# A change to a kernel

A Trainium2 kernel in raw Bass. Each change is traced through the code before it is run; then its result is given, and at the end why.

## The inputs

From the reference program:

~~~python
D_MODEL = 1024
BATCH = 1
SEQ = 256
DEPTH = 2
N_MIXERS = 2
N_EVEN = (DEPTH + 1) // 2
N_ODD = DEPTH // 2
NORM_EPS = 1e-6
RWKV_HEAD_DIM = 64
RWKV_HEADS = D_MODEL // RWKV_HEAD_DIM
LORA_DECAY = 64
LORA_AAA = 64
LORA_MV = 32
LORA_GATE = 160
LNX_EPS = 64e-5
N_SHIFT_MIX = 6
S5_GROUP = 16
S5_GROUPS = D_MODEL // S5_GROUP
S5_STATE = 64
S5_DT_MIN = 1e-3
S5_DT_MAX = 1e-1
S5_EIG_MAX = -1e-4
D_FF = 2816
N_EXPERTS = 8
TOP_K = 2
D_EXPERT = 3584
MOE_BLOCK = 256
kernel_name = 'rwkv7_s5_moe_hybrid'
~~~

The reference program's inputs, by name, type and shape:

~~~text
x: float32 [1, 256, 1024]
norm_mix: float32 [2, 1024]
norm_ffn: float32 [2, 1024]
final_norm: float32 [1024]
rwkv_mu: float32 [1, 6, 1024]
rwkv_w_rkv: float32 [1, 3, 1024, 1024]
rwkv_w0: float32 [1, 1024]
rwkv_w1: float32 [1, 1024, 64]
rwkv_w2: float32 [1, 64, 1024]
rwkv_a0: float32 [1, 1024]
rwkv_a1: float32 [1, 1024, 64]
rwkv_a2: float32 [1, 64, 1024]
rwkv_g1: float32 [1, 1024, 160]
rwkv_g2: float32 [1, 160, 1024]
rwkv_k_k: float32 [1, 1024]
rwkv_k_a: float32 [1, 1024]
rwkv_r_k: float32 [1, 16, 64]
rwkv_lnx_w: float32 [1, 1024]
rwkv_lnx_b: float32 [1, 1024]
rwkv_w_o: float32 [1, 1024, 1024]
rwkv_v0: float32 [0, 1024]
rwkv_v1: float32 [0, 1024, 32]
rwkv_v2: float32 [0, 32, 1024]
s5_lam_re: float32 [1, 64, 64]
s5_lam_im: float32 [1, 64, 64]
s5_log_step: float32 [1, 64]
s5_b_re: float32 [1, 64, 64, 16]
s5_b_im: float32 [1, 64, 64, 16]
s5_c_re: float32 [1, 64, 16, 64]
s5_c_im: float32 [1, 64, 16, 64]
s5_d: float32 [1, 1024]
s5_w_glu: float32 [1, 1024, 2048]
s5_b_glu: float32 [1, 2048]
ffn_gate: float32 [1, 1024, 2816]
ffn_up: float32 [1, 1024, 2816]
ffn_down: float32 [1, 2816, 1024]
moe_router: float32 [1, 1024, 8]
moe_gate: float32 [1, 8, 1024, 3584]
moe_up: float32 [1, 8, 1024, 3584]
moe_down: float32 [1, 8, 3584, 1024]
~~~

## The kernel

This version passes the check below. Parts that the changes do not touch are left out, as marked.

~~~python
from contextlib import ExitStack
import math
import numpy as np
import concourse.bass as bass
from concourse import mybir
F32 = mybir.dt.float32
I32 = mybir.dt.int32
U32 = mybir.dt.uint32
ALU = mybir.AluOpType
ACT = mybir.ActivationFunctionType
F32R = mybir.dt.float32r
AX_X = mybir.AxisListType.X
P = 128
D = 1024
T = 256
KC = D // P
HEADS, HD = 16, 64
FF, FE, NEXP = 2816, 3584, 8
STATES = 64
CH = 64
# ... lines 21 to 31 left out
STEP = 4
NQ = 4
CHUNKS = T // STEP
# ... lines 35 to 37 left out
STRIPS = SLOTS // 32
GROUPS = FM * STRIPS // 4
RA, RB = 7, 7
# ... lines 41 to 56 left out
def shape_constants():
# ... lines 58 to 60 left out
    own, u = s % CH, np.arange(CH)[None, :]
# ... lines 62 to 64 left out
    c[:, C_M2:C_M2 + CH] = own < u
    c[:, C_M2 + CH:C_M2 + 2 * CH] = own <= u
    c[:, C_EYE:C_EYE + CH] = own == u
    for l in range(LEVELS):
        b = 2 ** l
        c[:, C_LVL + l * CH:C_LVL + (l + 1) * CH] = (own // (2 * b) == u // (2 * b)) & (own // b % 2 == 0) & (u // b % 2 == 1)
# ... lines 71 to 79 left out
def build(nc, xT, prm_d, con_d, wsq, wffn, wglu, wmoe, lora1_d, lora2_d, s5p_d, s5b_d, s5c_d, rout_d, out_d):
    with ExitStack() as ctx:
# ... lines 82 to 89 left out
        def S(name):
            if name not in names:
                names[name] = ctx.enter_context(nc.semaphore(name))
            return names[name]
# ... lines 94 to 162 left out
        COS = at("COS", [P, 2 * NQ, T], F32, r(0))
        SIN = at("SIN", [P, 2 * NQ, T], F32, r(8))
# ... lines 165 to 167 left out
        CW = at("CW", [P, STEP + 1, 2, 32, 32], F32, r(16))
        BK2 = at("BK2", [P, 2, 32, 32], F32, r(56))
        BK = [CW[:, STEP], CW[:, 0], BK2[:, :, :, :]]
        MAG = at("MAG", [P, 2 * NQ, T], F32, r(16))
        BBT = [at(f"BBT{n}", [P, 2, KC, P], F32, r(o)) for n, o in enumerate((80, 104, 96, 56))]
        TAP = [at(f"TAP{n}", [P, 4, STEP, 32], F32, off=80 * 1024 + o * 4) for n, o in enumerate((C_RST, C_M2))]
        PQ = at("PQ", [P, NQ, 2, T], F32, 0)
# ... lines 175 to 180 left out
        HN = at("HN", [P, KC, T], F32, r(64))
# ... lines 182 to 193 left out
        S5T = at("S5T", [P, 21, 32], F32, off=r(112) * 1024 + 384)
# ... lines 195 to 218 left out
        PS = ctx.enter_context(nc.psum_tensor("PS", [P, 8, 512], F32))
        ident, ones = CON[:, C_ID:C_ID + P], CON[:, C_ONE:C_ONE + P]
        head_ones = CON[:, C_HEAD:C_HEAD + P]
        def prm(name, j=None):
            o = PARAMS.index(name) * KC
            if j is None:
                return PRM[:, o:o + KC].unsqueeze(2).to_broadcast([P, KC, T])
            return PRM[:, o + j:o + j + 1]
        def half(bank, h):
            return PS[:, bank, h * T:(h + 1) * T]
# ... lines 229 to 248 left out
        strip = lambda q: slice(32 * q, 32 * q + 32)
        ROUNDS = {4: (0, 0), 5: (0, 2), 6: (None, 0), 8: (1, 0), 9: (1, 2), 10: (2, 0), 11: (2, 2), 12: (3, 0), 13: (3, 2)}
        TURNED = (0, 6, 10, 14)
# ... lines 252 to 256 left out
        SPREAD_BANK = {0: 3, 1: 3, 2: 4, 4: 0}
# ... lines 258 to 261 left out
        def spread_scale(n, chunks):
            first = SPREAD_BANK[n]
            return PS[:, first:first + 4, 0:QT].unsqueeze(1).to_broadcast([P, chunks, 4, QT])
# ... lines 265 to 274 left out
        def _(sp):
# ... lines 276 to 278 left out
            def load(n, src):
                dest, landed, _ = item(n)
                sp.dma_start(dest[:, 0:src.shape[1]], src).then_inc(landed, 16)
# ... lines 282 to 303 left out
            sp.wait_ge(S("bu_ps"), 2 * NQ)
# ... lines 305 to 312 left out
            def load_block(b, ex, first=False):
                for p in range(NP + LAG):
                    if p < NP:
                        if p >= RA:
                            sp.wait_ge(S("m_gu"), pair_done(b, p - RA))
                        elif not first:
                            sp.wait_ge(S("m_gu"), pair_done(b - 1, p - RA + NP))
                        elif p >= 3:
                            sp.wait_ge(S("glu_used"), 2 * (p - 3) + 1)
                        load_a(b, p, ex)
                    if p >= LAG:
                        for i in (2 * (p - LAG), 2 * (p - LAG) + 1):
                            if not first or i >= RB:
                                sp.wait_ge(S("m_used"), b * FM + i - RB + 1)
                            elif i == RB - 1:
                                sp.wait_ge(S("glu_used"), NGLU)
                            load_b(b, i, ex)
            sp.wait_ge(S("yq_ps"), KC)
# ... lines 331 to 337 left out
            for g in range(NG):
                pair = slice(2 * g, 2 * g + 2)
                sp.wait_ge(S("n_out"), 24 + 2 * (g + 1))
                sp.dma_start(out_d[:, pair, :], HN[:, pair, :]).then_inc(S("out_sent"), 16)
            sp.wait_ge(S("out_sent"), 16 * NG)
        @block.scalar
        def _(act):
            def square(n, sq, chunks):
                act.activation(flat(sq[:, chunks, :]), flat(HT[:, chunks, :]), ACT.Square).then_inc(S("sq"), 1)
# ... lines 347 to 360 left out
            def project_out(m, part, dest):
                act.wait_ge(S("used"), 4 * m + part + 1)
                act.activation(flat(dest[:, 2 * part:2 * part + 2, :]), PS[:, part % 2, :], ACT.Copy)\
                   .then_inc(S("sq_out"), 1)
            def sigmoids(n):
                act.wait_ge(S("lora2_mm"), n + 1)
                for dest, name, bank in ((SG, "w0", 4), (AG, "a0", 6)):
                    for j in range(4 * n, 4 * n + 4):
                        act.activation(dest[:, j, :], half(bank + j % 4 // 2, j % 2), ACT.Sigmoid, bias=prm(name, j))\
# ... lines 370 to 379 left out
            def input_high(dest, src, ready):
                act.wait_ge(S("mixed"), ready)
                for h in halves:
                    act.activation(flat(dest[:, h, :]), flat(src[:, h, :]), ACT.Copy).then_inc(S("x_hi"), 1)
# ... lines 384 to 425 left out
            for g in range(NG):
                pair = slice(2 * g, 2 * g + 2)
                for n, dest in enumerate((VT, KT, BT)):
                    act.wait_ge(S("t_ps"), 4 * g + n + 1)
                    act.activation(dest[:, pair, :, :].rearrange("p a b c -> p (a b c)"), PS[:, 4 + n, :], ACT.Copy)\
# ... lines 431 to 492 left out
            for n in range(4):
                pair = slice(2 * n, 2 * n + 2)
                act.wait_ge(S("n_out"), 8 + 2 * (n + 1))
# ... lines 496 to 500 left out
            act.activation(S5T[:, 1, :], S5P[:, 2, :], ACT.Exp).then_inc(S("p_act"), 1)
            act.wait_ge(S("p_dve"), 1)
            act.activation(S5T[:, 4, :], S5T[:, 2, :], ACT.Tanh, scale=0.5).then_inc(S("p_act"), 1)
            act.wait_ge(S("p_dve"), 2)
            act.activation(S5T[:, 10, :], S5T[:, 8, :], ACT.Sin, scale=TWO_PI / 2).then_inc(S("p_act"), 1)
            act.activation(S5T[:, 13, :], S5T[:, 8, :], ACT.Sin, scale=TWO_PI).then_inc(S("p_act"), 1)
            def expand(dest, src, m, scale=1.0):
                for h in range(2):
                    own = slice(h * STATES, (h + 1) * STATES)
                    act.activation(dest[own, m, :, 16 * h:16 * h + 16], src[own, m, :, :], ACT.Copy, scale=scale)\
                       .then_inc(S("blk"), 1)
            def turned_back(k, n):
# ... lines 513 to 515 left out
                act.activation(flat(BBT[k][:, n // 2, n % 2 * 4:n % 2 * 4 + 4, :]), PS[:, 3, :], ACT.Copy).then_inc(S("bt_sb"), 1)
# ... lines 517 to 527 left out
            def between(t):
# ... lines 529 to 537 left out
                if t in (2, 7, 8, 10):
                    dest, src, ready = {2: (0, 1, 2), 7: (1, 2, 12), 8: (2, 1, 14), 10: (1, 2, 16)}[t]
# ... lines 540 to 542 left out
                    elif t == 10:
                        act.wait_ge(S("bt_ps"), TURNED[1] + 4)
                    for m in range(2):
                        expand(BK[dest], BD[src], m)
                if t == 9:
                    act.wait_ge(S("bb"), 10)
                    act.wait_ge(S("bt_ps"), 6)
                    expand(CW[:, STEP], CD[0], 0)
                    expand(CW[:, STEP], CD[0], 1, -1.0)
                if t in (16, 20):
                    n = (16, 20).index(t)
                    part = slice(NQ * n, NQ * n + NQ)
                    act.wait_ge(S("table"), NQ * (n + 1))
                    for x in (SIN, COS):
                        act.activation(flat(x[:, part, :]), flat(x[:, part, :]), ACT.Sin, scale=TWO_PI).then_inc(S("trig"), 1)
# ... lines 558 to 577 left out
            for c in range(0, KC, 2):
                act.wait_ge(S("yq_ps"), c + 2)
                act.activation(flat(HN[:, c:c + 2, :]), PS[:, c // 2, :], ACT.Gelu_apprx_tanh).then_inc(S("s_y"), 1)
# ... lines 581 to 604 left out
            def out_high(blocks):
                act.wait_ge(S("m_used"), blocks * FM)
                act.activation(OH[:, 0:768], flat(PS[:, 2:4, :])[0:SLOTS, 0:768], ACT.Copy, scale=GSL[:, 0:1]).then_inc(S("o_hi"), 1)
                for n in range(STRIPS):
                    act.activation(OQ[strip(n), :], flat(PS[:, 2:4, :])[96:128, n * 256:(n + 1) * 256], ACT.Copy).then_inc(S("o_q"), 1)
                act.wait_ge(S("o_q"), blocks * STRIPS)
                act.activation(OH[:, 768:D], OQ[:, :], ACT.Copy, scale=GSL[:, 0:1]).then_inc(S("o_hi"), 1)
            def steps(b, first, last):
                for g in range(GROUPS):
# ... lines 614 to 617 left out
                    if g == 1 and not first:
# ... lines 619 to 642 left out
        def _(pe):
            def keep_busy(count, bank, square=ident):
                for n in range(count):
                    pe.matmul(PS[:, bank, 0:P], square, square, start=True, stop=True)
            def norm_part(n, sq, part, start, stop, per=1):
                pe.wait_ge(S("sq"), (0, 2, 6, 10, 17)[n] + part + 1)
                one = ONE0[:, :] if n == 0 else ones
                for k in range(part * per, part * per + per):
                    for q in range(4):
                        mm = pe.matmul(PS[32 * q:32 * q + 32, SUM_BANK[n], 0:QT], one[:, 0:32], sq[:, k, q * QT:(q + 1) * QT],
                                       start=start and k == 0, stop=stop and k == KC - 1, skip_group_check=True)
# ... lines 654 to 701 left out
            def lora_out(n):
                for j in range(4 * n, 4 * n + 4):
                    for rows, bank in ((slice(0, 64), 4), (slice(64, 128), 6)):
                        mm = pe.matmul(half(bank + j % 4 // 2, j % 2), LORA2[rows, 0, j * P:(j + 1) * P], TL[rows, :],
# ... lines 706 to 709 left out
            for k in range(KC):
                pe.wait_ge(S("mixed"), k + 1)
                for part in range(2):
                    for h in range(2):
                        mm = pe.matmul(half(part, h), item(part)[0][:, h * D + k * P:h * D + (k + 1) * P], XK[:, k, :],
                                       start=k == 0 and h == 0, stop=k == KC - 1, skip_group_check=True)
# ... lines 716 to 721 left out
            for k in range(KC):
                for x, cols in ((XW, slice(0, 64)), (XA, slice(64, 128))):
                    mm = pe.matmul(PS[cols, 2, 0:T], LORA1[:, k, cols], x[:, k, :], start=k == 0, stop=k == KC - 1,
                                   skip_group_check=True)
# ... lines 726 to 735 left out
            def head_sums(src, bank, done):
                for j in range(KC):
                    mm = pe.matmul(half(bank + j // 2, j % 2), head_ones, src[:, j, :], start=True, stop=True)
                mm.then_inc(S(done), 1)
            quarter = lambda n: slice(32 * n, 32 * n + 32)
            def head_sum(j, src, bank):
                cols = slice(C_HSEL + 32 * (j % 2), C_HSEL + 32 * (j % 2) + 32)
                return pe.matmul(PS[quarter(j // 2), bank, 0:T], CON[:, cols], src[:, j, :], start=j % 2 == 0, stop=j % 2 == 1,
                                 skip_group_check=True)
            def spread(j, bank):
                cols = slice(C_SPR + P * (j % 2), C_SPR + P * (j % 2) + P)
                return pe.matmul(half(bank, j % 2), CON[quarter(j // 2), cols], NV[quarter(j // 2), :], start=True, stop=True)
# ... lines 748 to 791 left out
                            cols = (2 * jj + c2) * P
                            tr = pe.transpose(PS[:, 4 + n, cols:cols + P], src[:, 2 * g + jj, c2 * P:(c2 + 1) * P], ident)
                    tr.then_inc(S("t_ps"), 1)
                if g > 0:
                    pe.wait_ge(S("t_sb"), 4 * (g - 1) + 4)
                for jj in range(2):
                    for c2 in range(2):
                        cols = (2 * jj + c2) * P
                        tr = pe.transpose(PS[:, 7, cols:cols + P], flat(AR[:, 2 * g + jj, c2, 0, :, :]), ident)
                tr.then_inc(S("t_ps"), 1)
            def from_keys(g):
                if g >= 2:
                    pe.wait_ge(S("pv_sb"), g - 1)
                for jj, c2, hh in units:
                    n = unit_of(jj, 2 * c2, hh)
                    for odd in range(2):
                        mm = pe.matmul(PS[rows[1 - odd], g % 2, n * CH:(n + 1) * CH], MK[rows[odd], 0, g, n, :],
# ... lines 809 to 818 stand in the diff
                                       ident[rows[odd], rows[odd]], start=True, stop=True)
                mm.then_inc(S("x_ps"), 1)
            def left(l, g):
                m = 4 * (l - 1) + g
                pe.wait_ge(S("lt"), 4 * l + g + 1)
                pe.wait_ge(S("x_sb"), 4 * (l - 1) + g + 1)
                if m >= 2:
                    pe.wait_ge(S("y_sb"), m - 1)
                for n in range(8):
                    for odd in range(2):
                        mm = pe.matmul(PS[rows[1 - odd], m % 2, n * CH:(n + 1) * CH], LT[l % 2][rows[odd], g, n, :],
                                       XI[rows[odd], g, n, :], start=True, stop=True)
                mm.then_inc(S("y_ps"), 1)
            def both(l, g):
                n0 = 4 * l + g
                bank = 2 + 2 * (n0 % 2)
                pe.wait_ge(S("y_sb"), 4 * (l - 1) + g + 1)
                pe.wait_ge(S("z_sb"), z_done(n0 - 2))
                if l < LEVELS - 1:
                    pe.wait_ge(S("x_sb"), n0 - 1)
                for n in range(8):
                    for odd in range(2):
                        other = rows[1 - odd]
                        y, z = YS[other, g, n, :], ZI[other, g, n, :]
                        if l < LEVELS - 1:
                            mx = pe.matmul(PS[rows[odd], bank, n * CH:(n + 1) * CH], z, y, start=True, stop=True)
                        mz = pe.matmul(PS[other, bank + 1, n * CH:(n + 1) * CH], y, z, start=True, stop=True)
# ... lines 846 to 860 left out
            def into_states(g):
# ... lines 862 to 866 left out
                for c in range(3):
                    tok, c2 = rows[c % 2], c // 2
                    for jj in range(2):
                        for hh in range(2):
                            j, n, hc = 2 * g + jj, unit_of(jj, c, hh), slice(hh * HD, (hh + 1) * HD)
                            out = PS[rows[hh], 5 + c, j * CH:(j + 1) * CH]
                            pe.matmul(out, BT[tok, j, c2, hc], ug[tok, g % 2, n, 0, :], start=j == 0, stop=False,
                                      skip_group_check=True)
                            mm = pe.matmul(out, KT[tok, j, c2, hc], VT[tok, j, c2, hc], start=False, stop=True,
                                           skip_group_check=True)
# ... lines 877 to 881 left out
                for jj in range(2):
                    for c in (1, 2, 3):
                        for hh in range(2):
                            j, n, tok, bank = 2 * g + jj, unit_of(jj, c, hh), rows[c % 2], 2 + (c + 1) % 2
                            if c < 3:
                                pe.matmul(PS[rows[hh], bank, jj * CH:(jj + 1) * CH], ug[tok, g % 2, n, 1, :],
                                          BT[tok, j, c // 2, hh * HD:(hh + 1) * HD], start=True, stop=True)
                            cols = P + (jj if c == 2 else 2 * jj + c // 2) * CH
                            mm = pe.matmul(PS[rows[hh], bank, cols:cols + CH], ug[tok, g % 2, n, 1, :], MB[tok, 1, g, n, :],
                                           start=True, stop=True)
                mm.then_inc(S("g_ps"), 1)
            def chain_state(c):
# ... lines 894 to 896 left out
                for j in range(KC):
                    for hh in range(2):
                        mm = pe.matmul(PS[rows[hh], 5 + c, j * CH:(j + 1) * CH], GB[rows[hh], c - 1, j, :], SS[rows[hh], c - 1, j, :],
                                       start=False, stop=True, skip_group_check=True)
                mm.then_inc(S("c_ps"), 1)
            def own_outputs(g, odd):
                if odd:
                    pe.wait_ge(S("own"), g + 1)
                elif g == 0:
                    pe.wait_ge(S("x_sb"), 4 * (LEVELS - 1))
                elif g == 1:
                    pe.wait_ge(S("ug_act"), NG)
                elif g == 2:
# ... lines 910 to 913 left out
                for jj in range(2):
                    for c2 in range(2):
                        for hh in range(2):
# ... lines 917 to 919 left out
                            pe.matmul(out, VT[tok, j, c2, hc], MK[tok, 1, g, n, :], start=jj == 0 and c == 0, stop=False,
                                      skip_group_check=True)
                            mm = pe.matmul(out, PA[g // 2][tok, g % 2, n, 0, :], MB[tok, 1, g, n, :], start=False, stop=c == 0,
                                           skip_group_check=True)
                mm.then_inc(S("own_odd" if odd else "own"), 1)
# ... lines 925 to 935 left out
            def outputs_of_state(c):
# ... lines 937 to 939 left out
                for g in range(NG):
                    for jj in range(2):
                        for hh in range(2):
                            j = 2 * g + jj
                            out = PS[rows[hh], Y_BANK[g], jj * T + c * CH:jj * T + (c + 1) * CH]
                            mm = pe.matmul(out, SS[rows[hh], c - 1, j, :], RGS[rows[hh], j, RG_AT[c], :], start=False, stop=True,
                                           skip_group_check=True)
# ... lines 947 to 1011 left out
            for k in range(KC):
                if k % 2 == 0:
                    pe.wait_ge(S("yg"), k // 2 + 1)
                for h in range(2):
                    mm = pe.matmul(half(W_BANK[0], h), w[:, h * D + k * P:h * D + (k + 1) * P], T1[:, k, :],
                                   start=k == 0 and h == 0, stop=k == KC - 1, skip_group_check=True)
# ... lines 1018 to 1034 left out
            def three(out, w, first, xh, xl, k_count, start, stop):
                mm = None
                for k in range(k_count):
                    cols = slice(first + k * P, first + (k + 1) * P)
                    wh, wl = WHI[:, w, cols], WLO[:, w, cols]
                    for n, (a, b) in enumerate(((wh, xh(k)), (wh, xl(k)), (wl, xh(k)))):
                        mm = pe.matmul(out, a, b, start=start and k == 0 and n == 0,
                                       stop=stop and k == k_count - 1 and n == 2, skip_group_check=True)
# ... lines 1043 to 1067 left out
            def turn_round(k, n):
                done = TURNED[k] + n
                pe.wait_ge(S("blk"), (8, 24, 28, 36)[k])
                if done > 0:
                    pe.wait_ge(S("bt_sb"), done)
                for c in range(4):
                    first = 4 * (n % 2 * 4 + c)
                    tr = pe.transpose(PS[:, 3, c * P:(c + 1) * P], flat(BK[(0, 1, 2, 1)[k]][:, n // 2, first:first + 4, :]), ident)
                tr.then_inc(S("bt_ps"), 1)
            def tap_round(n):
                pe.wait_ge(S("blk"), 20)
                pe.wait_ge(S("bt_sb"), 4 + n)
                for c in range(4):
                    for m in range(2):
                        for q in range(NQ):
                            j = 4 * (4 * n + c) + q
                            mm = pe.matmul(PS[32 * q:32 * q + 32, 3, c * P:(c + 1) * P], BK[0][:, m, j, :], CW[:, 0:STEP, m, j, :],
                                           start=m == 0, stop=m == 1, skip_group_check=True)
                mm.then_inc(S("bt_ps"), 1)
            def prepare(t, x):
                if t in ROUNDS:
                    k, n = ROUNDS[t]
                    if k is None:
                        tap_round(n + x)
                    else:
                        turn_round(k, n + x)
            for t in range(NFFN):
                ffn_gate_up(t)
                prepare(t, 0)
                if t >= 1:
                    ffn_down(t - 1)
                prepare(t, 1)
            ffn_down(NFFN - 1)
            for g in range(NG):
                norm_part(2, SQ2, g, g == 0, g == NG - 1, 2)
                keep_busy((0, 1, 1, 7)[g], 1)
            spread_rows(2)
            keep_busy(3, 1)
            by_step = lambda x: x.rearrange("p (n i) -> p n i", i=STEP)
            def drive(part):
                for cc in range(4):
                    c = 4 * part + cc
                    if part == 0 or cc == 0:
                        pe.wait_ge(S("n_out"), 16 + (c + 1 if part == 0 else KC))
# ... lines 1112 to 1126 stand in the diff
                            pe.matmul(out[:, :, d:STEP], TAP[c // 4][strip(q), c % 4, d, :],
# ... lines 1128 to 1142 stand in the diff
                for h in range(2):
                    for k in chunks:
                        if t == 0 and h == 0:
                            pe.wait_ge(S("s_y"), k // 2 + 1)
                        mm = pe.matmul(half(4 + t % 4, h), GLUW[:, t, h * D + k * P:h * D + (k + 1) * P], HN[:, k, :],
                                       start=first and h == 0 and k == chunks[0], stop=k == KC - 1, skip_group_check=True)
                return mm
            def route_part(k):
                if k == 0:
                    pe.wait_ge(S("rout_in"), 16)
                pe.wait_ge(S("hg"), k + 1)
                for b in range(2):
                    mm = pe.matmul(PS[:, 0, 8 * b:8 * b + 8], HG[:, k, b * P:(b + 1) * P], ROUT[:, k, :],
                                   start=k == 0 and b == 0, stop=k == KC - 1, skip_group_check=True)
                return mm
            def square_part(k):
                if k < KC - 1:
                    pe.wait_ge(S("sq"), 10 + k + 1)
                else:
                    pe.wait_ge(S("hg"), NGLU + 1)
                for b in range(2):
                    mm = pe.matmul(PS[:, 3, b:b + 1], SQG[:, k, b * P:(b + 1) * P], ones[:, 0:1],
                                   start=k == 0 and b == 0, stop=k == KC - 1, skip_group_check=True)
                return mm
            pe.wait_ge(S("bt_sb"), 18)
            pe.wait_ge(S("n_var"), SUMMED[2])
            drive(0)
            drive(1)
            pe.wait_ge(S("taps"), 2)
            taps(0)
            taps(1)
            read_out(0)
            for t in range(4):
                pe.wait_ge(*glu_in(t))
                pe.wait_ge(S("s_lin"), NQ + t + 1)
                glu_part(t, range(0, 4), True)
            read_out(1)
            for t in range(NGLU):
                if t < 4:
                    mm = glu_part(t, range(4, 8), False)
                else:
                    pe.wait_ge(*glu_in(t))
                    pe.wait_ge(S("g_mul"), t - 3)
                    mm = glu_part(t, range(8), True)
                mm.then_inc(S("glu_used"), 1)
                if t > 0:
                    route_part(t - 1)
                    square_part(t - 1)
            def turn_tokens(b, chunks):
                for k in chunks:
# ... lines 1193 to 1203 left out
            pe.matmul(PS[:, 7, 0:16].rearrange("p (b e) -> p b e", b=2), cum, RT[:, :, 5, 0:8], start=True, stop=True,
                      skip_group_check=True)
            pe.matmul(PS[:, 7, 8:16], ones, m0, start=False, stop=True, skip_group_check=True).then_inc(S("logits"), 1)
            pe.matmul(PS[:, 0, 32:40], ones, m0, start=True, stop=False)
            pe.matmul(PS[:, 0, 32:40], ones, m1, start=False, stop=True).then_inc(S("logits"), 1)
            def gate_up(b, g):
# ... lines 1210 to 1212 left out
                for k in range(KC):
                    for a in range(4):
                        e, s = divmod(4 * r + a, STRIPS)
                        mm = pe.matmul(PS[strip(a), GU_BANK[r], 0:T], XGT[:, k, strip(s)],
                                       EXA[(2 * quad + e // 2) % RA][:, e % 2, k * T:(k + 1) * T], start=k == 0, stop=k == KC - 1,
                                       tile_position=(0, 32 * a), skip_group_check=True)
                mm.then_inc(S("m_gu"), 1)
            def down_region(i, r, start, stop):
                for a in range(4):
                    quarter, s = (r, a) if a < STRIPS else (STRIPS, r)
                    mm = pe.matmul(PS[strip(a), 2 + r // 2, r % 2 * 256:(r % 2 + 1) * 256],
                                   MHT[:, i % RB * SLOTS + 32 * s:i % RB * SLOTS + 32 * s + 32],
                                   EXB[i % RB][:, quarter * 256:(quarter + 1) * 256], start=start and r != 1, stop=stop,
                                   tile_position=(0, 32 * a), skip_group_check=True)
# ... lines 1227 to 1237 left out
            def gather(b):
                pe.wait_ge(S("sel"), 3 * b + 2)
                for k in range(KC):
                    for n in range(2):
                        for a in range(4):
                            first = k * P + 32 * a
                            mm = pe.matmul(PS[strip(a), 5 + k // 4, k % 4 * SLOTS:(k % 4 + 1) * SLOTS], XTOK[:, n, first:first + 32],
                                           SEL[:, n, :], start=n == 0, stop=n == 1, tile_position=(0, 32 * a), skip_group_check=True)
                mm.then_inc(S("xg_ps"), 1)
            def slots_back(b):
# ... lines 1248 to 1250 left out
                for n in range(2):
                    mm = pe.matmul(PS[0:SLOTS, 7, T:T + 1], SEL[:, n, :], GCOL[:, n, :], start=n == 0, stop=n == 1,
                                   skip_group_check=True)
# ... lines 1254 to 1262 left out
            def block(b, first, last):
                pe.wait_ge(S("xg_act"), 1 if first else b + 1)
                for g in range(GROUPS):
                    gate_up(b, g)
                    if g >= 2:
                        if g == 2 and not first:
# ... lines 1269 to 1271 left out
                        if g == 3 and not first:
                            scatter(b, 1)
                    elif not first:
# ... lines 1275 to 1279 left out
                    if g == GROUPS - 4 and not last:
                        if not first:
# ... lines 1282 to 1318 left out
        def _(dve):
# ... lines 1320 to 1339 left out
            for g in range(NG):
                pair = slice(2 * g, 2 * g + 2)
                dve.wait_ge(S("x_gain"), 2 * g + 2)
                tt(by_quarter(HNP[:, pair, 1:T + 1]), by_quarter(HNP[:, pair, 1:T + 1]), spread_scale(0, 2), ALU.mult)\
                    .then_inc(S("n_out"), 2)
                dve.wait_ge(S("n_out"), 2 * g + 2)
# ... lines 1346 to 1350 left out
            def mix(m, dest):
                for j in range(KC):
                    stt(dest[:, j, :], XX[:, j, :], prm(f"mu{m}", j), HNP[:, j, 1:T + 1], ALU.mult, ALU.add)\
# ... lines 1354 to 1362 left out
            def gated(g):
# ... lines 1364 to 1367 left out
                tt(GG[:, pair, :], gate, gain.unsqueeze(2).to_broadcast([P, 2, T]), ALU.mult).then_inc(S("gated"), 1)
# ... lines 1369 to 1381 left out
            def input_low(dest, src, high, first):
                for n, h in enumerate(halves):
                    dve.wait_ge(S("x_hi"), first + n + 1)
                    tt(flat(dest[:, h, :]), flat(src[:, h, :]), flat(high[:, h, :]).bitcast(F32), ALU.subtract)\
# ... lines 1386 to 1426 left out
            for g in range(NG):
                pair = slice(2 * g, 2 * g + 2)
                tokens = lambda x: x[:, pair, :].rearrange(by_chunk, t=CH)
                own = lambda x, odd: x[:, pair, :].rearrange("p u (c e t) -> p u c e t", e=2, t=CH)[:, :, :, odd, :]
                last = WC[:, pair, :].rearrange("p u c -> p (u c)").unsqueeze(2).to_broadcast([P, 8, CH])
# ... lines 1432 to 1434 left out
                for odd in range(2):
                    stt(AR[:, pair, :, 0, 1 - odd, :], own(KK, odd), -1.0, own(SG, odd), ALU.mult, ALU.mult).then_inc(S("hat_part"), 1)
                    tt(AR[:, pair, :, 1, 1 - odd, :], own(RR, odd), own(WD, odd), ALU.mult).then_inc(S("hat_part"), 1)
# ... lines 1438 to 1442 left out
            dve.wait_ge(S("kk_ps"), 3)
            for g in range(NG):
                pair = slice(2 * g, 2 * g + 2)
                dve.wait_ge(S("sq_out"), 9 + g)
                tt(flat(T3[:, pair, :]), PS[:, 4 + g, :], flat(VV[:, pair, :]), ALU.mult).then_inc(S("kk"), 1)
            causal = CON[:, C_M2:C_M2 + 2 * CH].rearrange("p (k t) -> p k t", k=2).unsqueeze(1).to_broadcast([P, 4, 2, CH])
            eye = CON[:, C_EYE:C_EYE + CH].unsqueeze(1).to_broadcast([P, 8, CH])
            eights = lambda bank: PS[:, bank, :].rearrange("p (a b) -> p a b", b=CH)
            dve.wait_ge(S("used"), 12)
            for g in range(NG):
                for n, dest in enumerate((MB, MK)):
                    dve.wait_ge(S("m_ps"), 2 * g + n + 1)
                    for hh in range(2):
                        tt(dest[:, :, g, hh::2, :].rearrange("p k u t -> p u k t"),
                           PS[:, 2 * n + hh, :].rearrange("p (u k t) -> p u k t", u=4, k=2), causal, ALU.mult).then_inc(S("m_sb"), 1)
            dve.wait_ge(S("kk"), 8)
# ... lines 1459 to 1465 stand in the diff
                        own, other = slice(odd * CH, odd * CH + CH), slice(CH - odd * CH, P - odd * CH)
                        tt(ZI[other, g], eye[own], LT[0][own, g], ALU.add).then_inc(S("z_sb"), 1)
                if l < LEVELS - 1:
                    dve.wait_ge(S("x_ps"), n0 + 1)
                    tt(XI[:, g], eye if l == 0 else XI[:, g], eights(bank), ALU.add).then_inc(S("x_sb"), 1)
                if l > 0:
                    dve.wait_ge(S("z_ps"), n0 - 3)
                    dve.wait_ge(S("z_sb"), z_done(n0 - 4))
                    tt(ZI[:, g], ZI[:, g], eights(bank + 1), ALU.add).then_inc(S("z_sb"), 1)
                if n0 in (9, 13, 17, 21):
                    gated((n0 - 9) // 4)
            dve.wait_ge(S("dw"), 2)
            for g in range(NG):
                pair = slice(2 * g, 2 * g + 2)
                dve.wait_ge(S("ug_ps"), g + 1)
                dve.tensor_copy(PA[g // 2][:, g % 2, 4:8, :, :].rearrange("p a b c -> p (a b c)"), PS[:, 1, :]).then_inc(S("ug_dve"), 1)
# ... lines 1482 to 1549 left out
            for g in range(NG):
                pair = slice(2 * g, 2 * g + 2)
                dve.wait_ge(S("x_gain"), 8 + 2 * g + 2)
                tt(by_quarter(HNF[:, pair, :]), by_quarter(HNF[:, pair, :]), spread_scale(1, 2), ALU.mult).then_inc(S("n_out"), 2)
# ... lines 1554 to 1558 left out
            q = lambda n: S5T[:, n, :]
# ... lines 1560 to 1590 left out
                link(tt(q(9), q(9), q(17), ALU.add))
                link(tt(q(9), q(9), q(16), ALU.mult))
                link(tt(q(15), q(15), q(0), ALU.mult))
                link(tt(q(14), q(14), lam_im, ALU.mult))
                link(tt(q(15), q(15), q(14), ALU.subtract))
                link(tt(q(15), q(15), q(16), ALU.mult))
            coef = lambda n: S5T[:, n, :].unsqueeze(2).to_broadcast([P, 32, 16])
            tok = CON[:, C_TOK + STEP - 1:C_TOK + T:STEP]
            made = [0]
            def complex_by(dest, src, c_re, c_im):
                u, w = BCT
                for m, op in ((0, ALU.subtract), (1, ALU.add)):
                    if made[0] > 0:
                        dve.wait_ge(S("bb"), made[0])
                    made[0] += 1
                    tt(u[:, :, :], src[:, m], coef(c_re), ALU.mult)
                    link(tt(w[:, :, :], src[:, 1 - m], coef(c_im), ALU.mult))
# ... lines 1608 to 1614 stand in the diff
                link(ts(cos, cos, MAGIC, None, ALU.subtract))
                for own, j in tiles:
                    stt(SIN[:, n, own], tok, S5T[:, 8, j:j + 1], COS[:, n, own], ALU.mult, ALU.subtract).then_inc(S("t_sin"), 1)
                dve.wait_ge(S("t_sin"), 4 * n + 4)
                link(ts(cos, sin, 0.25, MAGIC, ALU.add, ALU.add))
                link(ts(cos, cos, MAGIC, 0.25, ALU.subtract, ALU.subtract))
                tt(cos, sin, cos, ALU.subtract).then_inc(S("table"), 1)
                dve.wait_ge(S("table"), n + 1)
            def prepare(t):
                if t == 0:
                    parameters()
                elif t == 1:
                    dve.wait_ge(S("b_in"), 32)
                    complex_by(BD[1], BD[0], 9, 15)
                elif t < 6:
                    if t == 2:
                        dve.wait_ge(S("c_in"), 32)
                    elif t == 5:
                        dve.wait_ge(S("blk"), 4)
                        link(tt(E32[:, :], CON[:, C_EYE:C_EYE + 32], CON[:, C_EYE + 32:C_EYE + 64], ALU.add))
                        o = PARAMS.index("s5_d") * KC
                        link(tt(DD[:, :, :], E32[:, :].unsqueeze(1).to_broadcast([P, KC, 32]),
                                PRM[:, o:o + KC].unsqueeze(2).to_broadcast([P, KC, 32]), ALU.mult))
                    dve.wait_ge(S("bb"), 2 * t - 2)
                    complex_by(CD[(t - 1) % 4], CD[t - 2], 18, 19)
                elif t < 9:
                    if t > 6:
                        dve.wait_ge(S("blk"), (8, 24)[t - 7])
                    dve.wait_ge(S("bb"), 2 * t - 2)
                    complex_by(BD[1 + (t - 5) % 2], BD[1 + t % 2], 18, 19)
                elif t == 9:
                    dve.wait_ge(S("bt_sb"), 6)
                    for n in range(2):
                        tt(TAP[n][:, :, 0, :], TAP[n][:, :, 0, :], DD[:, 4 * n:4 * n + 4, :], ALU.add).then_inc(S("taps"), 1)
                elif 11 <= t < 19:
                    dve.wait_ge(S("blk"), 36)
                    table(t - 11)
# ... lines 1652 to 1659 stand in the diff
            for t in range(NFFN):
                dve.wait_ge(S("f_silu"), t + 1)
                tt(FHF[:, t % 2, :], FSG[:, t % 2, :], half(t % 3, 1), ALU.mult).then_inc(S("f_mul"), 1)
                if t + 2 < NFFN:
                    ffn_lo_a(t + 2, 0)
                dve.wait_ge(S("f_hh"), t + 1)
                tt(FHL[:, t % 2, :], FHF[:, t % 2, :], FHH[:, t % 2, :].bitcast(F32), ALU.subtract).then_inc(S("f_hl"), 1)
                if t + 2 < NFFN:
                    ffn_lo_a(t + 2, 1)
                if t + 1 < NFFN:
                    ffn_lo_b(t + 1)
                prepare(t)
            for g in range(NG):
                pair = slice(2 * g, 2 * g + 2)
                if g < NG - 1:
                    dve.wait_ge(S("f_ps"), NFFN + g + 1)
                else:
                    dve.wait_ge(S("used"), NSQ + NFFN)
                tt(flat(HT[:, pair, :]), flat(HT[:, pair, :]), PS[:, 4 + g, :], ALU.add).then_inc(S("h_out"), 1)
            dve.wait_ge(S("h_out"), 8)
            scale_of_tokens(2)
            for j in range(KC):
                one = slice(j, j + 1)
                stt(by_quarter(HN[:, one, :])[:, 0], by_quarter(HT[:, one, :])[:, 0], prm("mix1", j), spread_scale(2, 1)[:, 0], ALU.mult, ALU.mult)\
                    .then_inc(S("n_out"), 1)
            def turn_by(n):
                v = n % 2
# ... lines 1687 to 1695 stand in the diff
                dve.wait_ge(S("s_ab"), n + 1)
                tt(SA[:, v, 0, :], SA[:, v, 0, :], SB_[:, v, 1, :], ALU.add).then_inc(S("s_rot"), 1)
                tt(SA[:, v, 1, :], SA[:, v, 1, :], SB_[:, v, 0, :], ALU.subtract).then_inc(S("s_rot"), 1)
            def scan(n):
                v = n % 2
                dve.wait_ge(S("s_rot"), 2 * n + 2)
                if n >= 2:
                    dve.wait_ge(S("s_prod"), 4 * n - 6)
                for m in range(2):
                    dve.tensor_tensor_scan(SGS[:, v, m, :], MAG[:, n, :], SA[:, v, m, :], 0.0, ALU.mult, ALU.add).then_inc(S("s_g"), 1)
            dve.wait_ge(S("mag"), 2)
            dve.wait_ge(S("trig"), 4)
            turn_by(0)
            rotate(0)
            for n in range(2 * NQ):
                if n < 2 * NQ - 1:
                    turn_by(n + 1)
                scan(n)
                if n < 2 * NQ - 1:
# ... lines 1715 to 1724 left out
            wide = lambda n, c=0: RT[:, :, n, c:c + 1].to_broadcast([P, 2, 8])
            iota8 = CON[:, C_E8:C_E8 + 8].unsqueeze(1).to_broadcast([P, 2, 8])
# ... lines 1727 to 1770 left out
            def blocks_in_order():
                wide_row = lambda x: x.rearrange("p a b -> p (a b)")
                experts = CON[0:1, C_E8:C_E8 + 8].unsqueeze(1).to_broadcast([1, 2, 8])
# ... lines 1774 to 1788 left out
            def product(b, g):
# ... lines 1790 to 1794 left out
                for a in range(4):
                    first = (4 * g + a) % (RB * STRIPS) * 32
                    for q in range(4):
                        tr = dve.transpose(MHT[strip(q), first:first + 32], MHF[strip(a), strip(q)])
                tr.then_inc(S("m_ht"), 1)
            def last_quarter(n):
                dve.tensor_copy(OQ[strip(n), :], flat(PS[:, 2:4, :])[96:128, n * 256:(n + 1) * 256]).then_inc(S("o_q"), 1)
# ... lines 1802 to 1811 left out
            def steps(b, first, last):
                for g in range(GROUPS):
                    product(b, g)
                    if g == 1 and not first:
                        out_low(b)
                    if g in (2, 3) and not first:
# ... lines 1818 to 1827 left out
                    if g == 9 and first:
# ... lines 1829 to 1851 left out
            for n, h in enumerate(halves):
                dve.wait_ge(S("scat_ps"), 2 * last_block + 3 + n)
                bank = (5, 0)[n]
                tt(flat(HT[:, h, :]), flat(HT[:, h, :]), flat(PS[:, bank:bank + 2, :]), ALU.add).then_inc(S("h_moe"), 1)
            scale_of_tokens(4)
            for g in range(NG):
                pair = slice(2 * g, 2 * g + 2)
                dve.wait_ge(S("end_g"), g // 2 + 1)
                tt(by_quarter(HN[:, pair, :]), by_quarter(HN[:, pair, :]), spread_scale(4, 2), ALU.mult).then_inc(S("n_out"), 2)
        @block.gpsimd
        def _(pool):
            tt = pool.tensor_tensor
            pool.wait_ge(S("tables_in"), 16)
            eye = CON[:, C_EYE:C_EYE + CH].unsqueeze(1).to_broadcast([P, KC, CH])
            pool.wait_ge(S("hat"), NG)
            pool.wait_ge(S("used"), 12)
            for c in range(2):
                tt(DW[:, c], eye, WC[:, :, c + 1].unsqueeze(2).to_broadcast([P, KC, CH]), ALU.mult).then_inc(S("dw"), 1)
            for l in range(LEVELS):
                mask = CON[:, C_LVL + l * CH:C_LVL + (l + 1) * CH].unsqueeze(1).to_broadcast([P, 8, CH])
                for g in range(NG):
# ... lines 1873 to 1875 left out
                    elif l == 2:
                        pool.wait_ge(S("x_ps"), g + 1)
                        pool.wait_ge(S("z_sb"), z_done(g))
                    elif l > 2:
                        pool.wait_ge(S("y_ps"), 4 * (l - 3) + g + 1)
                    tt(LT[l % 2][:, g], MB[:, 0, g], mask, ALU.mult).then_inc(S("lt"), 1)
            pool.wait_ge(S("yg"), 4)
            pool.dma_start(S5P[:, :, :], s5p_d).then_inc(S("s5_in"), 16)
            for m in range(2):
                pool.dma_start(BD[0][:, m].rearrange("p a b -> p (a b)"), s5b_d[m]).then_inc(S("b_in"), 16)
            for m in range(2):
                pool.dma_start(CD[0][:, m].rearrange("p a b -> p (a b)"), s5c_d[m]).then_inc(S("c_in"), 16)
            pool.wait_ge(S("used"), NSQ)
            pool.memset(CW[:, :, :, :, :].rearrange("p a b c d -> p (a b c d)"), 0.0).then_inc(S("zero"), 1)
            pool.memset(BK2[:, :, :, :].rearrange("p a b c -> p (a b c)"), 0.0).then_inc(S("zero"), 1)
            pool.wait_ge(S("trig"), 4)
            pool.wait_ge(S("used"), NSQ + NFFN)
            for n in range(2 * NQ):
                v, q = n % 2, n % NQ
                pool.wait_ge(S("s_g"), 2 * n + 2)
                if n > 0:
                    pool.wait_ge(S("s_prod"), 4 * n)
# ... lines 1898 to 1904 stand in the diff
            gain = PARAMS.index("final") * KC
            pool.wait_ge(S("meta"), 1)
            last_block = pool.value_load(META[0:1, 0:1], min_val=NEXP - 1, max_val=NEXP - 1 + MORE)
            for n, h in enumerate(halves):
                pool.wait_ge(S("h_moe"), 2 * last_block + n + 3)
                of_half = PRM[:, gain + 4 * n:gain + 4 * n + 4].unsqueeze(2).to_broadcast([P, KC // 2, T])
                tt(HN[:, h, :], HT[:, h, :], of_half, ALU.mult).then_inc(S("end_g"), 1)
def kernel(**inputs):
    import concourse.bacc as bacc
    from concourse.bass_utils import run_bass_kernel_spmd
    g = {k: np.asarray(v) for k, v in inputs.items()}
    col = lambda v: v.reshape(KC, P).T
    vectors = [g["norm_mix"][0], g["norm_mix"][1], g["norm_ffn"][0], g["norm_ffn"][1], g["final_norm"],
               *g["rwkv_mu"][0], g["rwkv_w0"][0], g["rwkv_a0"][0], g["rwkv_k_k"][0], g["rwkv_k_a"][0],
               g["rwkv_r_k"][0].reshape(D), g["rwkv_lnx_w"][0], g["rwkv_lnx_b"][0], g["s5_d"][0],
               g["s5_b_glu"][0][:D], g["s5_b_glu"][0][D:]]
    def columns(w):
# ... lines 1922 to 1961 left out
~~~

## The check

Each version is built for the chip and then run in the instruction-level simulator with its race detector on. The run must end, and the outputs must be finite and agree with the reference within bounds. A version can fail by a data race, a semaphore race, a deadlock, NaN or inf, wrong values, a read of memory that it has not written, or a refusal by the build. The simulator fills memory that was never written with NaN and refuses most reads of bytes that still belong to an earlier tile.

## Change 1, to the kernel above

~~~diff
--- before.py
+++ after.py
@@ -809,10 +809,8 @@
                                        VT[rows[odd], 2 * g + jj, c2, hh * HD:(hh + 1) * HD], start=True, stop=True)
                 mm.then_inc(S("pv_ps"), 1)
             def first_level(g):
-                bank = 2 + 2 * (g % 2)
+                bank = 2 + g
                 pe.wait_ge(S("lt"), g + 1)
-                if g >= 2:
-                    pe.wait_ge(S("x_sb"), g - 1)
                 for n in range(8):
                     for odd in range(2):
                         mm = pe.matmul(PS[rows[odd], bank, n * CH:(n + 1) * CH], LT[0][rows[odd], g, n, :],
@@ -1112,15 +1110,15 @@
                     for m in range(2):
                         for i in range(STEP):
                             for q in range(NQ):
-                                first = m * T + cc * CHUNKS
+                                first = cc * 2 * CHUNKS + m * CHUNKS if part == 0 else m * T + cc * CHUNKS
                                 mm = pe.matmul(PS[:, 4 * part + q, first:first + CHUNKS], BBT[STEP - 1 - i][strip(q), m, c, :],
                                                by_step(HN[strip(q), c, :])[:, :, i], start=i == 0, stop=i == STEP - 1,
                                                tile_position=(32 * q, 0), skip_group_check=True)
-                                if cc == 3 and m == 1 and i == STEP - 1:
+                                if m == 1 and i == STEP - 1 and (q == NQ - 1 if part == 0 else cc == 3):
                                     mm.then_inc(S("bu_ps"), 1)
             def taps(part):
+                pe.wait_ge(S("s_lin"), NQ)
                 for c in range(4 * part, 4 * part + 4):
-                    pe.wait_ge(S("s_lin"), c // 2 + 1)
                     for d in range(STEP):
                         for q in range(NQ):
                             out = by_step(PS[strip(q), c // 2, c % 2 * T:(c % 2 + 1) * T])
@@ -1128,15 +1126,19 @@
                                       by_step(HN[strip(q), c, :])[:, :, 0:STEP - d], start=c % 2 == 0 and d == 0, stop=False,
                                       tile_position=(32 * q, 32 * q), skip_group_check=True)
             def read_out(part):
-                pe.wait_ge(S("s_prod"), 16 * (part + 1))
                 for cc in range(4):
                     c = 4 * part + cc
+                    if part == 0:
+                        pe.wait_ge(S("s_prod"), 4 * (c + 1))
+                    elif cc == 0:
+                        pe.wait_ge(S("s_prod"), 8 * NQ)
                     for i in range(STEP):
                         for m in range(2):
                             for q in range(NQ):
                                 out = by_step(PS[strip(q), c // 2, c % 2 * T:(c % 2 + 1) * T])
+                                slot, first = (cc, q * CHUNKS) if part == 0 else (q, cc * CHUNKS)
                                 mm = pe.matmul(out[:, 1:CHUNKS, i], CW[:, i + 1, m, 4 * c + q, :],
-                                               PQ[:, q, m, cc * CHUNKS:(cc + 1) * CHUNKS - 1], start=False,
+                                               PQ[:, slot, m, first:first + CHUNKS - 1], start=False,
                                                stop=i == STEP - 1 and m == 1, skip_group_check=True)
                     mm.then_inc(S("yq_ps"), 1)
             def glu_part(t, chunks, first):
@@ -1459,7 +1461,7 @@
             link(tt(T3[:, :, :], T3[:, :, :], prm("ln_b"), ALU.add))
             for n0 in range(4 * LEVELS):
                 l, g = n0 // 4, n0 % 4
-                bank = 2 + 2 * (n0 % 2)
+                bank = 2 + g if l == 0 else 2 + 2 * (n0 % 2)
                 if l == 0:
                     dve.wait_ge(S("lt"), n0 + 1)
                     for odd in range(2):
@@ -1608,7 +1610,7 @@
                     tt(dest[:, m], u[:, :, :], w[:, :, :], op).then_inc(S("bb"), 1)
             def table(n):
                 sin, cos = SIN[:, n, :], COS[:, n, :]
-                tiles = [(slice(cc * CHUNKS, (cc + 1) * CHUNKS), 16 * (n // NQ) + 4 * cc + n % NQ) for cc in range(4)]
+                tiles = [(slice(cc * CHUNKS, (cc + 1) * CHUNKS), 4 * n + cc if n < NQ else 16 + 4 * cc + n - NQ) for cc in range(4)]
                 for own, j in tiles:
                     ts(COS[:, n, own], tok, S5T[:, 8, j:j + 1], MAGIC, ALU.mult, ALU.add).then_inc(S("t_round"), 1)
                 dve.wait_ge(S("t_round"), 4 * n + 4)
@@ -1652,8 +1654,8 @@
                 elif t == 19:
                     dve.wait_ge(S("bt_ps"), 18)
                     for part in range(2):
-                        own = MAG[:, NQ * part:NQ * part + NQ, :].rearrange("p q (c n) -> p q c n", c=4)
-                        mag = S5T[:, 20, 16 * part:16 * part + 16].rearrange("p (c q) -> p q c", q=NQ)
+                        own = MAG[:, NQ * part:NQ * part + NQ, :].rearrange("p u (b n) -> p u b n", b=4)
+                        mag = S5T[:, 20, 16 * part:16 * part + 16].rearrange("p (c q) -> p c q" if part == 0 else "p (c q) -> p q c", q=NQ)
                         link(dve.tensor_copy(own, mag.unsqueeze(3).to_broadcast([P, NQ, 4, CHUNKS])))
                         dve.memset(own[:, :, :, 0], 0.0).then_inc(S("mag"), 1)
             ffn_lo_b(0)
@@ -1687,9 +1689,15 @@
                 dve.wait_ge(S("bu_ps"), n + 1)
                 if n >= 2:
                     dve.wait_ge(S("s_g"), 2 * n - 2)
-                bu = PS[:, n, :].rearrange("p (a t) -> p a t", a=2)
                 for x, trig, done in ((SA, COS, "s_ab"), (SB_, SIN, "s_lin")):
-                    tt(x[:, v, :, :], bu, trig[:, n:n + 1, :].to_broadcast([P, 2, T]), ALU.mult).then_inc(S(done), 1)
+                    if n < NQ:
+                        bu = PS[:, 0:NQ, 2 * CHUNKS * n:2 * CHUNKS * (n + 1)].rearrange("p q (m t) -> p m q t", m=2)
+                        dest = x[:, v, :, :].rearrange("p m (q t) -> p m q t", q=NQ)
+                        angle = trig[:, n, :].rearrange("p (q t) -> p q t", q=NQ).unsqueeze(1).to_broadcast([P, 2, NQ, CHUNKS])
+                    else:
+                        bu, dest = PS[:, n, :].rearrange("p (a t) -> p a t", a=2), x[:, v, :, :]
+                        angle = trig[:, n:n + 1, :].to_broadcast([P, 2, T])
+                    tt(dest, bu, angle, ALU.mult).then_inc(S(done), 1)
             def rotate(n):
                 v = n % 2
                 dve.wait_ge(S("s_lin"), n + 1)
@@ -1898,7 +1906,7 @@
                 for x, trig in ((SPC, COS), (SPS, SIN)):
                     tt(x[:, :, :], SGS[:, v, :, :], trig[:, n:n + 1, :].to_broadcast([P, 2, T]), ALU.mult).then_inc(S("s_prod"), 1)
                 if n >= NQ:
-                    pool.wait_ge(S("yq_ps"), 4)
+                    pool.wait_ge(S("yq_ps"), n - NQ + 1)
                 pool.wait_ge(S("s_prod"), 4 * n + 2)
                 tt(PQ[:, q, 0, :], SPC[:, 0, :], SPS[:, 1, :], ALU.subtract).then_inc(S("s_prod"), 1)
                 tt(PQ[:, q, 1, :], SPS[:, 0, :], SPC[:, 1, :], ALU.add).then_inc(S("s_prod"), 1)
~~~

### Trace

1. Inventory in diff order.
 - Hunk 1: `first_level` writes bank `2 + g` (2 to 5) instead of 2 and 4, and drops its wait on `x_sb`.
 - Hunk 2: `drive(0)` changes its columns inside banks 0 to 3 and its `bu_ps` increments. `taps` waits once on `s_lin`. Hunk 3: `read_out(0)` waits per c and indexes PQ by `slot, first`.
 - Hunk 4: the DVE's level-0 bank follows hunk 1.
 - Hunk 5: `table` picks other columns of S5T for n < 4.
 - Hunk 6: MAG is laid out c-major for part 0.
 - Hunk 7: `turn_by` reads four banks at once for n < 4.
 - Hunk 8: the Pool waits `yq_ps >= n - NQ + 1`.

2. `first_level` against its reader. PE writes bank 2 for g=0, then 3, 4 and 5. The DVE at n0=0..3 uses `bank = 2 + g if l == 0`, so it reads 2, 3, 4, 5 after `x_ps >= n0 + 1`. The four groups share no bank, so the removed `x_sb` wait is not needed among them.
   Next use: `both(1,0)` has n0=4 and writes banks 2 and 3 after `x_sb >= 3`, which covers the reads of groups 0 and 1. `both(1,1)` has n0=5 and writes 4 and 5 after `x_sb >= 4`, covering groups 2 and 3. `left(1, g)` keeps its own `x_sb` wait before reading XI.

3. Earlier users of banks 3 and 5. Bank 3 held the MK products, read by the DVE through `m_sb`. Bank 5 held transposes copied to KT by ACT through `t_sb`. The Pool waits before `lt`, the call order and the PE waits on `m_sb` and final `t_sb` are in left-out lines. Bank 5 for g=3 needs the KT copy of g=3 finished (`t_sb` 14), and no printed line shows that. This remains open and carries no verdict.

4. `drive(0)` by hand. For cc=0, m=0: `first` = 0; m=1: 64. For cc=1: 128 and 192. For cc=3: 384 and 448, ending at 512, the bank's edge. Each q goes to its own bank `PS[:, q, ...]`, so the four row tiles do not share a bank. In one bank the groups (cc, m) run one after another: i=0 has `start`, i=3 has `stop`. A later start clears written bits of the bank but leaves finished data, so values hold.
   Counts: part 0 increments at m=1, i=3, q=3, once per cc, giving 4. Part 1 increments at cc=3 for each q, giving 4. The total is 8, which equals the `2 * NQ` that sp awaits. Matmuls complete in program order by the Trainium skill's TensorE page, so the increment on q=3 covers q=0..2.

5. Who reads these banks, and when? `turn_by(0)` does `dve.wait_ge(S("bu_ps"), n + 1)`, that is 1, then reads `PS[:, 0:NQ, 0:128]`: banks 0, 1, 2, 3, all 128 partitions. At `bu_ps` = 1 PE has finished only cc=0. Its next instructions are cc=1, m=0, i=0, writing banks 0 to 3 at columns 128:192, also on all partitions. The bytes are disjoint, but the banks and all four quadrants coincide.

6. Does something else order the DVE read after cc=3, or hold PE back? PE at cc=1 waits `n_out >= 18`, at cc=2 19, at cc=3 20. Those come from the `stt` loop, all eight of which precede `turn_by(0)` on the DVE, so they do not hold PE until the read is over.
   The DVE side also waits `mag >= 2` and `trig >= 4`. `mag` is the DVE's own and `trig` comes from ACT's sines, which precede this phase. Neither follows from cc=1..3. So the read of `turn_by(0)` and the writes of cc=1, 2, 3 are unordered. `turn_by(1)` at `bu_ps >= 2` stands likewise against cc=2 and 3.

7. Was that so before the change? Then `bu_ps` came at `cc == 3 and m == 1 and i == STEP - 1`, per q, when bank q had received its last write. `turn_by(n)` read only `PS[:, n, :]`. So the bank was complete before the read, while PE was on other banks. The change breaks exactly that property.

8. Can they coincide in time? Each cc issues 32 float matmuls over 64 columns. The DVE passes eight short `stt` instructions and then begins `turn_by(0)` as soon as cc=0 is done. The reads are released early precisely so that PE is still driving cc=1 to 3. The Trainium skill's PSUM page says a TensorE write and a VectorE read on one bank and quadrant at once raise PSUM_COLLISION, even at disjoint columns, and return wrong data; it asks for guarding by bank, not by address.

9. `taps` and later writers. The single wait `s_lin >= NQ` comes after all four `SB_` reads of banks 0 to 3, and `s_ab` of the same n precedes it on the DVE. `taps(1)` writes banks 2 and 3, covered too. The glu parts keep `s_lin >= NQ + t + 1` for banks 4 to 7.

10. Index agreement for n < 4. `table(1)`, cc=2: column 4+2=6, that is c=1, q=2. In `turn_by(1)` the columns of SA run over q with m outside, so block 2 holds q=2 from bank 2, columns 128:256. MAG with "p c q" puts c=1, q=2 in unit 1, block 2. In `read_out(0)` at c=1, q=2 the operand is PQ slot 1, columns 128:191, with `CW[..., 6, :]`. All agree. For n=5, the column is 16+4cc+1, as before.
   The operands of `tt` have three free dims (2, 4, 64) with a zero step in `angle` only, and one PSUM input; legal.

11. PQ reuse. `read_out(0)` at c waits `s_prod >= 4(c+1)`; the Pool adds 4 per n, so tile c is written. The Pool at n=4 overwrites slot 0 after `yq_ps >= 1`, and slot 0 is read only at cc=0. At n=7 it waits for 4. `read_out(1)` waits 32, as the old count did. PE issues `read_out(0)` before anything that needs n=4's products, so no cycle forms.

12. Weighing. Values, counts and the wait graph work out; the hidden waits behind bank 5 remain open. The fault met is the PSUM bank shared without order: `turn_by(0)` reads banks 0 to 3 at `bu_ps` 1 while `drive(0)` still writes cc=1 to 3 into them. The doubt is whether the detector works by bank or by bytes, as columns are disjoint. The forecast is a data race reported on those banks, between the DVE's `tt` and PE's matmul.

Verdict before the run: it fails with a data race (chance of passing: 27 in 100).

### Result

The version failed with a data race.

~~~text
PsumBankConflict: PSUM bank conflict (core 0): DVE READ(PS) and the earlier PE WRITE(PS) both use PSUM bank 0, partitions 0-31, and nothing orders them: the earlier instruction is PE instruction #4261 and engine DVE is only synchronized with PE instructions through #4252.
Prior Instruction I-7439 :  PE Matmult out=[dt.float32@PS_set+128:[[4096, 128], [1, 64]]] in=[dt.float32@HN_145_set+258:[[2048, 32], [4, 64]], dt.float32@BBT1_133_set+128:[[2048, 32], [1, 128]]] start_tensor_calc=False stop_tensor_calc=False tile_size=(32, 128) tile_position=(0, 0) 
Current Instruction I-18889 : DVE TensorTensor wait:S[bu_ps]>=1 out=[dt.float32@SA_142_set:[[1024, 128], [1, 512]]] in=[dt.float32@PS_set:[[4096, 128], [64, 2], [512, 4], [1, 64]], dt.float32@COS_118_set:[[2048, 128], [0, 2], [1, 256]]] op=AluOpType.mult  update:S[s_ab]++1
~~~

## Trying a fix

Step 5 found it: the DVE read released by `bu_ps` >= 1 is ordered only through PE #4252, while PE #4261 writes bank 0 at `PS_set+128`, cc=1's columns. `turn_by` must wait for all `NQ` increments of part 0; later counts stay.

~~~diff
--- before.py
+++ after.py
@@ -1687,5 +1687,5 @@
             def turn_by(n):
                 v = n % 2
-                dve.wait_ge(S("bu_ps"), n + 1)
+                dve.wait_ge(S("bu_ps"), max(n + 1, NQ))
                 if n >= 2:
                     dve.wait_ge(S("s_g"), 2 * n - 2)
~~~

At `bu_ps` 4 the last matmul of `drive(0)` is done, and `drive(1)` writes only banks 4 to 7, so reads of banks 0 to 3 meet no writer before `taps`, which waits for `s_lin` 4. No cycle arises: `drive(0)` needs only `n_out` 20, which the DVE gives earlier. The remaining risk is a later fault in the per-tile `PQ` handover or the c-major values; their counts and indices agree on recount. Chance of passing: 90 in 100.

The patched version passed the check.

The pass confirms that, with `max(n + 1, NQ)`, the check finds no unordered access to banks 0 to 3 and no later fault; the patched version was not run on a chip. The patch cures the fault. It gives up the overlap of `turn_by(0)` to `turn_by(2)` with `drive(0)`: no printed wait uses `bu_ps` 1 to 3 any more. The new layout and the per-tile `PQ` handover stay, though no run tested a hunk alone.

## Why change 1 failed

The rule is PSUM's, from the Trainium skill's PSUM page: two engines must be kept in order by bank and 32-partition quadrant, disjoint columns included. Before the change, each bank's `bu_ps` increment came with its last write in `drive`, and `turn_by(n)` read that bank alone.

On a chip (not run) overlap would raise `PSUM_COLLISION` and return wrong data, by the PSUM page.

The trace in hindsight. The forecast was right. Steps 5 and 6 decided it, and both hold. The recount agrees on 32 matmuls per chunk, eight `bu_ps` increments and column 6 for `table(1)` at cc=2; `t_sb` 14 for the KT copy of g=3 rests on increments in left-out lines. The result settles step 12's doubt: the detector goes by bank and partitions, since the columns 0:128 and 128:192 are disjoint. Step 3 rested on left-out lines about bank 5; the patched version keeps `bank = 2 + g`, and its run raised no complaint there.

To carry over. When a change packs several chunks into the same PSUM banks and signals per chunk, check whether the reader that each signal releases shares a bank and quadrant with matmuls of later chunks that nothing orders against it; disjoint columns do not help.
